# A change to a kernel

A Trainium2 kernel in Tile. Each change is traced through the code before it is run; then its result is given, and at the end why.

## The inputs

From the reference program:

~~~python
D_MODEL = 1024
BATCH = 1
SEQ = 1024
DEPTH = 1
GMLP_WIDTH = 512
GMLP_GROUPS = 8
GMLP_HEAD = GMLP_WIDTH // GMLP_GROUPS
CHUNK = 128
S5_WIDTH = 256
S5_GROUP_CH = 16
S5_GROUPS = S5_WIDTH // S5_GROUP_CH
S5_STATE = 64
P_TOTAL = 2 * GMLP_WIDTH + S5_WIDTH + 2 * D_MODEL
N_EXPERTS = 16
CAPACITY_FACTOR = 2
EXPERT_FF = 2048
EPS = 1e-6
HEAD_DIM = 128
HEADS_PER_GROUP = 4
DILATION_GROUPS = ((128, 1), (512, 4), (2048, 16))
N_GROUPS = 3
ATT_WIDTH = HEADS_PER_GROUP * HEAD_DIM
QKV_WIDTH = N_GROUPS * ATT_WIDTH
BAND_BLOCK = 128
LRU_WIDTH = D_MODEL
LRU_BLOCKS = 16
LRU_BLOCK_DIM = LRU_WIDTH // LRU_BLOCKS
CONV_WIDTH = 4
LRU_C = 8.0
N_BRANCHES = 2
NORM_EPS = 1e-6
NEG_INF = -1e30
SPLIT_SIZES = (QKV_WIDTH, QKV_WIDTH, QKV_WIDTH, ATT_WIDTH, LRU_WIDTH, LRU_WIDTH, N_BRANCHES * D_MODEL)
IN_WIDTH = 3 * QKV_WIDTH + ATT_WIDTH + 2 * LRU_WIDTH + N_BRANCHES * D_MODEL
_drawn_inputs = setup_inputs
def setup_inputs(seed=0):
    out = dict(first_inputs(seed))
    for name, value in second_inputs(seed + 1).items():
        if name != "x":
            out[name + "_2"] = value
    return out
def setup_inputs(seed=0):
    import zlib
    import numpy as np
    out = dict(_drawn_inputs(seed))
    spreads = {}
    factors = {'norm1_g': 3.227,
     'b_gate': 8.0,
     'gmlp_ln_g': 6.155,
     'gmlp_ln_b': 5.856,
     's5_lam_re': 200.0,
     's5_lam_im': 24.304,
     's5_log_dt': 79.424,
     's5_b_re': 149.784,
     's5_b_im': 140.304,
     's5_c_re': 172.504,
     's5_c_im': 107.4,
     's5_b_glu': 23.855,
     'norm2_g': 4.029,
     'final_g': 2.755,
     'b_mod_2': 4.299,
     'g_pre_2': 3.155,
     'conv_b_2': 6.723,
     'b_rg_2': 64.0,
     'b_ig_2': 64.0,
     'g_post_2': 11.455}
    for name, (base, spread) in spreads.items():
        noise = np.random.default_rng([zlib.crc32(name.encode()), seed]).standard_normal(out[name].shape)
        drawn = base * np.exp(spread * noise) if base else spread * noise
        out[name] = __import__('jax').numpy.asarray(drawn.astype(out[name].dtype))
    for name, factor in factors.items():
        out[name] = (out[name] * factor).astype(out[name].dtype)
    return out
~~~

## The kernel

This version passes the check below. Parts that the changes do not touch are left out, as marked.

~~~python
import math
import numpy as np
import concourse.bass as bass
import concourse.tile as tile
from concourse import mybir
from contextlib import ExitStack
F32 = mybir.dt.float32
FR = mybir.dt.float32r
BF = mybir.dt.bfloat16
I32 = mybir.dt.int32
AF = mybir.ActivationFunctionType
OP = mybir.AluOpType
# ... lines 13 to 26 left out
SMW = _lay([("ident", 128), ("anti", 128), ("ones", 128), ("g1", 8), ("bg", 16), ("bs", 8), ("bglu", 2),
            ("lre", 16), ("lim", 16), ("ldt", 16), ("dsk", 16), ("wr", 128), ("own", 16),
# ... lines 29 to 41 left out
def prep(inp):
# ... lines 43 to 53 left out
    def put(n, v):
        c, w = SM[n]
        sm[:v.shape[0], c:c + w] = v
    put("ident", np.eye(128, dtype=f))
    put("anti", np.eye(128, dtype=f)[::-1])
    put("ones", np.ones((128, 128), f))
    put("g1", a["norm1_g"][0].reshape(8, 128).T)
    put("bg", a["b_gate"][0].reshape(16, 128).T)
    put("bs", a["gmlp_b_s"][0].T)
    put("bglu", a["s5_b_glu"][0].reshape(2, 128).T)
    sp = lambda v: v.reshape(2, 8, 128).transpose(2, 0, 1).reshape(128, 16)
    put("lre", sp(a["s5_lam_re"][0]))
    put("lim", sp(a["s5_lam_im"][0]))
    put("ldt", sp(np.repeat(a["s5_log_dt"][0][:, :, None], 64, 2)))
    put("dsk", a["s5_d"][0].T)
    put("wr", a["w_router"][0].reshape(8, 128, 16).transpose(1, 0, 2).reshape(128, 128))
    put("g2c", a["norm2_g"][0].reshape(8, 128).T)
    colv = lambda v: v.reshape(-1, 128).T
    put("cT", colv(a["c_2"][0]))
    put("bsh", colv(a["b_mod_2"][0, :1024]))
    put("bsc", colv(a["b_mod_2"][0, 1024:2048]))
    put("gpre", colv(a["g_pre_2"][0]))
    put("fgc", colv(a["final_g"]))
# ... lines 77 to 90 left out
    put("own", (ee[:, None] == np.arange(16)[None, :]).astype(f))
# ... lines 92 to 131 left out
    o["wsT"] = np.ascontiguousarray(a["gmlp_w_s"][0].transpose(2, 0, 1)).reshape(128, 1024)
# ... lines 133 to 138 left out
class K:
    def __init__(s, tc, ins, ctx):
        s.tc, s.nc, s.i, s.ctx = tc, tc.nc, ins, ctx
        s.pp = ctx.enter_context(tc.tile_pool(name="pp", bufs=8, space=PSUM))
        s.dp = ctx.enter_context(tc.tile_pool(name="dp", bufs=1, space=DRAM))
        s.base = ctx.enter_context(tc.tile_pool(name="base", bufs=1))
        s.pool = s.base
# ... lines 146 to 161 left out
    def t(s, shape, tag, bufs=1, dt=F32, pool=None):
        return (pool or s.pool).tile(shape, dt, name=s.nm(tag), tag=tag, bufs=bufs)
    def g(s, tag, bufs=1, dt=F32, pool=None):
        return s.t([128, 1024], tag, bufs, dt, pool)
    NR, NH = 4, 3
    def a(s, dt=FR):
        return s.t([128, 1024], "A", 16, dt, s.base)
    MW = (1152, 1152, 1152, 1040, 1040, 1040)
    def m(s, q, n=1024, dt=F32):
        return s.t([128, s.MW[q]], f"m{q}", 1, dt, s.base)[:, :n]
    def wraw(s, n=1024):
        return s.t([128, n], "wr", s.NR, pool=s.base)
    def wload(s, src, eng=None):
        raw = s.wraw()
        (eng or s.nc.sync).dma_start(raw, src)
        return raw
    def split(s, raw, hi=None, lo=None, eng=None):
        if hi is None:
            hi = s.g("wh", s.NH, FR, s.base)
            lo = s.g("wl", s.NH, FR, s.base)
# ... lines 182 to 226 left out
    def expm1(s, x, n, new):
        v = s.nc.vector
        xc, k, r, p, e = (new(n) for _ in range(5))
        ki = new(n).bitcast(I32)
# ... lines 231 to 250 left out
class Pair:
    OPS = dict(P1="11", P2="12", P3="s4", P4="22", P5="s1", P6="s2", P7="s3")
    def __init__(s, k, srcs, places, part, done, new=None):
        s.k, s.o, s.part, s.done, s.t = k, places, part, done, None
        s.new = new or (lambda n: k.t([128, 1024 if n == "t12" else 512], n, 2 if n == "p1" else 1))
# ... lines 256 to 258 left out
    def sums(s, eng=None):
        eng = eng or s.k.nc.vector
        s.t = s.new("t12")
# ... lines 262 to 272 left out
    def D(s):
        k = s.k
        s.d = k.g("wh", k.NH, FR, k.base), k.g("wl", k.NH, FR, k.base)
        k.split(s.raw[0][:, 512:], s.d[0][:, :512], s.d[1][:, :512])
    def product(s, p, n, w, o, start):
        for kk in range(4):
# ... lines 279 to 282 left out
    def first(s):
# ... lines 284 to 286 left out
        s.p1 = s.new("p1")
# ... lines 288 to 291 left out
    def rest(s, after):
# ... lines 293 to 295 left out
        u2 = s.new("u2")
# ... lines 297 to 300 left out
        u5 = s.new("u5")
# ... lines 302 to 312 left out
class Mod:
    def __init__(s, k):
        s.k, s.n = k, 0
        c, nc = k.c, k.nc
        s.sc = k.t([128, 8], "msc", pool=k.base)
        nc.scalar.activation(s.sc, c("cT"), AF.Sigmoid)
        nc.vector.tensor_tensor(s.sc, s.sc, c("cT"), op=OP.mult)
        k.gs, k.sh = k.t([128, 8], "mgs", pool=k.base), k.t([128, 8], "msh", pool=k.base)
        k.gpd = k.dp.tile([128, 1024], F32, name="gpd", tag="gpd")
    def step(s, tag):
        k, nc = s.k, s.k.nc
        V = nc.vector
        th, kk = s.n // 8, s.n % 8
        s.n += 1
        raw = k.wload(k.i["w_mod"][kk * 128:(kk + 1) * 128, th * 1024:(th + 1) * 1024])
        if kk == 0:
            s.acc = k.g(tag)
            V.tensor_scalar(s.acc, raw, s.sc[:, 0:1], None, op0=OP.mult)
        else:
            V.scalar_tensor_tensor(s.acc, raw, s.sc[:, kk:kk + 1], s.acc, op0=OP.mult, op1=OP.add)
        if kk < 7:
            return
        c = k.c
        ones = c("ones")
        if th < 2:
            p = k.ps("pb")
            for m in range(8):
                k.mm(p[:, m:m + 1], s.acc[:, m * 128:(m + 1) * 128], ones[:, :1], True, True)
            if th == 0:
                V.tensor_tensor(k.sh, p[:, :8], c("bsh"), op=OP.add)
            else:
                V.tensor_tensor(k.gs, p[:, :8], c("bsc"), op=OP.add)
                V.scalar_tensor_tensor(k.gs, k.gs, 1.0, c("gpre"), op0=OP.add, op1=OP.mult)
                V.tensor_tensor(k.gs, k.gs, c("fgc"), op=OP.mult)
        else:
            gp, bg = k.wraw(), k.wraw()
            for t, n in ((gp, "gpost"), (bg, "bgate2")):
                a = k.i[n]
                nc.sync.dma_start(t, bass.AP(tensor=a.tensor, offset=a.offset, ap=[[0, 128], [1, 1024]]))
            for h in range(2):
                hs = slice(h * 512, h * 512 + 512)
                p = k.ps("pb")
                k.mm(p, ones, s.acc[:, hs], True, True)
                V.tensor_tensor(bg[:, hs], p, bg[:, hs], op=OP.add)
                V.tensor_tensor(gp[:, hs], gp[:, hs], bg[:, hs], op=OP.mult)
            nc.sync.dma_start(k.gpd, gp)
def block2(k, out, dbg=None):
    nc, i, c = k.nc, k.i, k.c
    V, S, SY, GP = nc.vector, nc.scalar, nc.sync, nc.gpsimd
# ... lines 362 to 364 left out
    halves = [slice(0, 512), slice(512, 1024)]
# ... lines 366 to 368 left out
    sq = k.t([128, SQW], "sq", pool=k.base)
# ... lines 370 to 376 left out
        SY.dma_start(t, bass.AP(tensor=a.tensor, offset=a.offset, ap=[[0, 128], [1, 1024]]))
    class Spill:
        def __init__(s, dst):
            s.dst = dst
        def one(s, h, p):
            st = k.t([128, 512], "st", 2)
            S.activation(st, p, AF.Copy)
            SY.dma_start(s.dst[:, halves[h]], st)
        def two(s, h, a, b):
            st = k.t([128, 512], "st", 2)
            V.tensor_tensor(st, a, b, op=ADD)
            SY.dma_start(s.dst[:, halves[h]], st)
    class Keep:
        def __init__(s, dst):
            s.dst = dst
        def one(s, h, p):
            S.activation(s.dst[:, halves[h]], p, AF.Copy)
        def two(s, h, a, b):
            V.tensor_tensor(s.dst[:, halves[h]], a, b, op=ADD)
    class Merge:
        def __init__(s, m, q):
            s.dst, s.gate = yd[m], k.m(q)
            SY.dma_start(s.gate, mgd[8 + m])
            S.activation(s.gate, s.gate, AF.Sigmoid)
        def one(s, h, p):
            st = k.t([128, 512], "st", 2)
            V.tensor_tensor(st, p, s.gate[:, halves[h]], op=MUL)
            SY.dma_start(s.dst[:, halves[h]], st)
        def two(s, h, a, b):
            st = k.t([128, 512], "st", 2)
            V.tensor_tensor(st, a, b, op=ADD)
            V.tensor_tensor(st, st, s.gate[:, halves[h]], op=MUL)
            SY.dma_start(s.dst[:, halves[h]], st)
    hgd = [dram(f"hgd{f}") for f in range(8)]
    hsd = {n: [dram(f"h{n}d{x}") for x in range(2)] for n in ("s1", "s2", "s3", "s4")}
# ... lines 412 to 416 left out
    col = dict(q=Q0, k=K0, v=V0)
    running, pending = [], []
    def tick():
        if running and next(running[0], running) is running:
# ... lines 421 to 441 left out
    def part(n, kk, of=ops):
        sl = slice((kk % 2) * 512, (kk % 2) * 512 + 512)
        return tuple(z[kk // 2][:, sl] for z in of[n])
    def pairs(n):
# ... lines 446 to 449 left out
        return Pair(k, [src for src, _ in cols[n]], [mk for _, mk in cols[n]], lambda x, kk: part(x, kk, ops if n < NI else gops), done)
    lam = cq("lam")
    z8 = lambda: k.t([128, 8], k.nm("sp"), pool=pq)
    ax, s_, s2, pz, mx = z8(), z8(), z8(), z8(), z8()
    m8, p4 = z8(), z8()
    def softplus():
        hold(V.scalar_tensor_tensor(ax, lam, -1.0, lam, op0=MUL, op1=OP.min), 3)
        z, _ = k.expm1(ax, 8, lambda n: z8())
        V.tensor_scalar(s2, z, 2.0, None, op0=ADD)
        V.reciprocal(s2, s2)
        V.tensor_tensor(s_, z, s2, op=MUL)
        V.tensor_tensor(s2, s_, s_, op=MUL)
        V.tensor_scalar(pz, s2, 1.0 / 19, None, op0=MUL)
        for n in (17, 15, 13, 11, 9, 7, 5, 3):
            V.scalar_tensor_tensor(pz, pz, 1.0 / n, s2, op0=ADD, op1=MUL)
# ... lines 465 to 469 left out
    def lru(f, u):
# ... lines 471 to 474 left out
        ws = [tuple(k.t([128, 128], n + q, 1, FR) for q in "hl") for n in ("wrg", "wig")]
        for raw, w in zip((uc, r), ws):
# ... lines 477 to 480 left out
        for j in (1, 2, 3):
            V.scalar_tensor_tensor(uc, u[:, 3 - j:1027 - j], cw[:, j:j + 1], uc, op0=MUL, op1=ADD)
            yield
        if "uc" in dbg:
            SY.dma_start(dbg["uc"][f * 128:(f + 1) * 128, :], uc)
        yield
        uh, ul = k.split(uc, k.m(4, 1024, FR), k.m(3, 1024, FR))
        yield
        P = []
        for wh, wl in ws:
            for hs in halves:
                P.append(k.ps("pb"))
                k.mm3(P[-1], wh, wl, uh[:, hs], ul[:, hs], True, True)
            if not P[2:]:
                yield
        ig, d = k.m(3), k.m(4)
        for p, (b, o, hs) in zip(P, ((b, o, hs) for b, o in (("brg", r), ("big", ig)) for hs in halves)):
            S.activation(o[:, hs], p, AF.Sigmoid, bias=cq(b)[:, fs])
        yield
# ... lines 500 to 503 left out
        yield
        S.activation(r, r, AF.Copy, scale=0.5, bias=0.5)
        V.scalar_tensor_tensor(d, t, 1.0, r, op0=ADD, op1=MUL)
        yield
        V.scalar_tensor_tensor(r, d, -2.0, r, op0=ADD, op1=MUL)
        S.activation(t, t, AF.Sqrt)
        yield
        V.tensor_scalar(d, r, -2.0, -1.0, op0=MUL, op1=ADD)
        yield
# ... lines 513 to 515 left out
        yield
        S.activation(sg, sg, AF.Silu)
        V.tensor_tensor(uc, uc, r, op=MUL)
        yield
# ... lines 520 to 522 left out
        yield
        V.tensor_tensor(r, r, sg, op=MUL)
        SY.dma_start(hgd[f], r)
    def sums():
        lo, hi = halves
        todo = None
        for x in range(5):
            if x < 4:
# ... lines 531 to 533 left out
                yield
            if todo:
                put, g_, r_, t_ = todo
                GP.tensor_tensor(t_[:, lo], g_[:, hi], r_[:, hi], op=ADD)
                put("s1", t_[:, lo])
                GP.tensor_tensor(g_[:, hi], g_[:, lo], g_[:, hi], op=SUB)
                put("s3", g_[:, hi])
                yield
                GP.tensor_tensor(t_[:, hi], t_[:, lo], g_[:, lo], op=SUB)
                put("s2", t_[:, hi])
                GP.tensor_tensor(r_[:, lo], r_[:, lo], t_[:, hi], op=SUB)
                put("s4", r_[:, lo])
                yield
            todo = (lambda n, z, x=x: SY.dma_start(hsd[n][x // 2][:, halves[x % 2]], z)), g, r, t
# ... lines 548 to 557 left out
    class Head:
# ... lines 559 to 567 left out
        def turn_v(s):
            s.v = k.m(3)
            for h in range(2):
# ... lines 571 to 573 left out
                S.activation(s.v[:, halves[h]], p, AF.Copy)
# ... lines 575 to 628 left out
    def attention():
# ... lines 630 to 633 left out
        yield
        yield
        for x in range(len(units) + 1):
# ... lines 637 to 644 left out
            yield
# ... lines 646 to 651 left out
            yield
# ... lines 653 to 658 left out
        for j in range(4):
            R = nxt
            yield
# ... lines 662 to 670 left out
            yield
# ... lines 672 to 678 left out
            for g in range(3):
                V.tensor_tensor(o3[g], o3[g], bc(w[:, g], 2, 128), op=MUL)
                yield
            V.tensor_tensor(o3[0], o3[0], o3[1], op=ADD)
            yield
# ... lines 684 to 686 left out
            yield
            for h, hs in enumerate(halves):
# ... lines 689 to 693 left out
    xs = [k.a(F32) for _ in range(8)]
    def room(n):
        z = [k.g("S", 12, FR) if n in ("s2", "s3", "s4") else k.a() for _ in range(4)]
# ... lines 697 to 705 left out
    y, yh, yl, oh = (k.g("S", 12, dt) for dt in (F32, FR, FR, FR))
# ... lines 707 to 710 left out
    for h, hs in enumerate(halves):
        S.activation(yh[:, hs], Dn[h], AF.Copy, scale=prob)
        V.scalar_tensor_tensor(yl[:, hs], Dn[h], prob, yh[:, hs], op0=MUL, op1=SUB)
    for h, hs in enumerate(halves):
# ... lines 715 to 717 left out
    p0, p1 = pairs(0), pairs(1)
    a2 = [k.g("S", 12) for _ in range(4)]
    for tt in range(4, 8):
        SY.dma_start(xs[tt], k.acc[rows(tt), :])
    F = [k.m(q) for q in range(4)]
# ... lines 723 to 749 left out
    va, vb = (k.t([128, 8], "sq1", 2) for _ in range(2))
    zs = []
    for t4 in range(4):
        for h, hs in enumerate(halves):
# ... lines 754 to 762 left out
    p0.A(GP)
# ... lines 764 to 766 left out
    p0.sums(GP)
    p1.sums(GP)
    a11 = [F[kk][:, :512] for kk in range(4)]
    a12 = [F[kk][:, 512:1024] for kk in range(4)]
    for kk in range(8):
        dst = (a11 + a12)[kk]
# ... lines 773 to 776 left out
    p0.B()
    hold(k.parts[1], 1)
    dg = norms(vb)
    p0.first()
    room("s1")
    room("s2")
    a21 = [z[:, :512] for z in a2]
    a22 = [z[:, 512:] for z in a2]
    s1 = [k.m(4 + kk // 2)[:, :1024] if kk % 2 == 0 else None for kk in range(4)]
    s1 = [s1[kk // 2 * 2][:, (kk % 2) * 512:(kk % 2) * 512 + 512] for kk in range(4)]
    for kk in range(4):
        turned(1, kk, a21[kk], dg)
        turned(1, kk + 4, a22[kk], dg)
        V.tensor_tensor(s1[kk], a21[kk], a22[kk], op=ADD)
        V.tensor_tensor(a21[kk], a11[kk], a21[kk], op=SUB)
        V.tensor_tensor(a11[kk], s1[kk], a11[kk], op=SUB)
        split("s2", kk, a11[kk])
        GP.tensor_tensor(a12[kk], a12[kk], a11[kk], op=SUB)
    p1.first()
    p0.second()
# ... lines 797 to 799 left out
    room("s3")
    p0.C()
    p0.D()
    for n, z in (("s1", s1), ("s3", a21), ("22", a22)):
        for kk in range(4):
            split(n, kk, z[kk])
    room("s4")
    for kk in range(4):
        x = split("s4", kk, a12[kk])
# ... lines 809 to 812 left out
    def gload(n):
        raws[n] = []
        for x in range(2):
# ... lines 816 to 821 left out
            for y, hs in enumerate(halves):
                SY.dma_start(z[:, hs], hgd[(4 if n[1] == "2" else 0) + 2 * x + y][:, halves[n[0] == "2"]])
    def gput(n, then=None):
        z = [k.g("S", 12, FR) if n in ("s2", "s3", "s4") else k.a() for _ in range(4)]
# ... lines 826 to 830 left out
    def gated(js):
        for j in js:
            o, g = k.m((4 + j) % 6), k.wraw()
# ... lines 834 to 841 left out
    late = {(NI - 1, 3): lambda: gput("11", "s1"), (NI - 1, 0): lambda: gput("s2", "s3"), (NI - 1, 1): lambda: gput("12", "s4"),
            (NI - 1, 2): lambda: gput("s1", "22"), (NI - 1, 4): lambda: gput("s3"), (NI, 3): lambda: gput("s4"), (NI, 0): lambda: gput("22"),
            (NP - 2, 0): lambda: gated((0, 1)), (NP - 1, 0): lambda: osplit((0, 1)), (NP - 1, 1): lambda: gated((2, 3)),
            (NP - 1, 2): lambda: osplit((2, 3))}
    pair = [p0, p1]
    for n in range(NP):
        if n > 1:
            if n == NI - 1:
                while running:
                    tick()
                for z in ("11", "s2", "12"):
                    gload(z)
            pair[n].first()
# ... lines 855 to 859 left out
        if n + 1 < NP and n:
            pair.append(pairs(n + 1))
        def after(x):
            if x == 3:
                if n > 1:
                    pair[n].second()
                    pair[n].D()
            elif n + 1 < NP:
                if n or x:
                    (pair[n + 1].A, pair[n + 1].B, pair[n + 1].C)[x]()
# ... lines 870 to 874 left out
        pair[n].rest(after)
# ... lines 876 to 881 left out
    B = lambda dt=FR: k.g("B", 16, dt)
    def fproj(w, nk, xh, xl):
        raw = k.wraw()
        n = nk * 128
        SY.dma_start(raw[:, :n], w)
        wh, wl = k.g("wh", k.NH, FR, k.base), k.g("wl", k.NH, FR, k.base)
        k.split(raw[:, :n], wh[:, :n], wl[:, :n])
        ps = []
        for hs in halves:
            p = k.ps("pa")
            for kk in range(nk):
                cs = slice(kk * 128, kk * 128 + 128)
                k.mm3(p, wh[:, cs], wl[:, cs], xh[kk][:, hs], xl[kk][:, hs], kk == 0, kk == nk - 1)
            ps.append(p)
        return ps
    oh, ol = zip(*O)
    M, wo = [], []
    for m in range(8):
# ... lines 900 to 904 left out
        for h, hs in enumerate(halves):
# ... lines 906 to 916 left out
    for tt in range(8):
# ... lines 918 to 923 left out
        for h, hs in enumerate(halves):
# ... lines 925 to 935 left out
        for h, hs in enumerate(halves):
# ... lines 937 to 940 left out
def block1(k, dbg=None):
    nc, i = k.nc, k.i
    V, S, PE, SY, GP = nc.vector, nc.scalar, nc.tensor, nc.sync, nc.gpsimd
# ... lines 944 to 951 left out
    k.pb = PB.__enter__()
    P1 = k.tc.tile_pool(name="P1", bufs=1)
    k.pool = P1.__enter__()
    w_in, xT = i["w_in"], i["xT"]
    ws_p, xh, xl = [], [], []
    for kk in range(8):
        raw = k.wload(xT[kk * 128:(kk + 1) * 128, :])
        if kk % 4 == 0:
            ws_p.append(k.split(k.wload(w_in[4, kk // 4])))
        h, l = k.a(), k.a()
        S.activation(h, raw, AF.Copy, scale=c("g1")[:, kk:kk + 1])
        V.scalar_tensor_tensor(l, raw, c("g1")[:, kk:kk + 1], h, op0=OP.mult, op1=OP.subtract)
        xh.append(h)
        xl.append(l)
    s5raw = k.g("s5raw")
    SY.dma_start(s5raw, i["s5"])
    pv = [k.split(k.wload(w_in[2, q])) for q in range(2)]
    ps_s = [k.ps("pb") for _ in range(4)]
    for kk in range(8):
        wh, wl = ws_p[kk // 4]
        for j in range(8):
            o = ps_s[j // 2][:, (j % 2) * 256:(j % 2) * 256 + 256]
            sl = slice(j, T, 8)
            cs = slice((kk % 4) * 256, (kk % 4) * 256 + 256)
            k.mm3(o, xh[kk][:, sl], xl[kk][:, sl], wh[:, cs], wl[:, cs], kk == 0 and j % 2 == 0, kk == 7)
    vs = [k.g("U", 4, pool=k.pb) for _ in range(4)]
    def project(c0, hc, pc=None, pair=False):
        pc = pc or [k.split(k.wload(w_in[c0 // 256 + hc, q])) for q in range(2)]
        for tt in range(8):
            if not pair or tt % 2 == 0:
                p = k.ps()
            o = p[:, tt % 2 * 256:tt % 2 * 256 + 256] if pair else p[:, :256]
            for kk in range(8):
                wh, wl = pc[kk // 4]
                cs = slice((kk % 4) * 256, (kk % 4) * 256 + 256)
                sl = slice(tt * 128, tt * 128 + 128)
                k.mm3(o, xh[kk][:, sl], xl[kk][:, sl], wh[:, cs], wl[:, cs], kk == 0, kk == 7)
            yield o, tt, vs[tt // 2][:, (tt % 2) * 512 + hc * 256:(tt % 2) * 512 + hc * 256 + 256]
    ssq = k.t([128, 8], "ssq")
    xpv = i["xp"].rearrange("(c j) d -> c j d", j=8)
    for j in range(8):
        xj = k.m(j % 4)
        SY.dma_start(xj, xpv[:, j, :])
        S.activation(k.m(4 + j % 2), xj, AF.Square, accum_out=ssq[:, j:j + 1])
    V.tensor_scalar(ssq, ssq, 1.0 / D, EPS, op0=OP.mult, op1=OP.add)
    r_p = k.rsqrt(ssq, 8, "rq")
    rd = k.m(4)
    V.tensor_tensor(rd.rearrange("p (c j) -> p c j", j=8), bc(ident, 2, 8), bc(r_p, 1, 128), op=OP.mult)
    r_bc = k.g("r_bc", pool=k.pb)
    for h in range(2):
        p = k.ps("pb")
        k.mm(p, ones, rd[:, h * 512:(h + 1) * 512], start=True, stop=True)
        S.activation(r_bc[:, h * 512:(h + 1) * 512], p, AF.Copy)
    r_t = k.t([128, 8], "r_t", pool=k.pb)
    V.tensor_tensor(rd.rearrange("p (n t) -> p n t", n=8), r_bc.rearrange("p (n t) -> p n t", n=8), bc(ident, 1, 8), op=OP.mult)
    V.tensor_reduce(r_t, rd.rearrange("p (n t) -> p n t", n=8), axis=AX.X, op=OP.add)
    ss = [k.g("s", 2) for _ in range(2)]
    for j in range(8):
        for hf in range(2):
            p = ps_s[j // 2][:, (j % 2) * 256 + hf * 128:(j % 2) * 256 + hf * 128 + 128].rearrange("p (g h) -> p g h", h=16)
            S.activation(ss[hf].rearrange("p (g j h) -> p g j h", g=8, j=8)[:, :, j, :], p, AF.Copy, scale=r_p[:, j:j + 1])
    v0 = list(project(512, 0, pv, True))
    pv = [k.split(k.wload(w_in[3, q])) for q in range(2)]
    if "s" in dbg:
        for hf in range(2):
            SY.dma_start(dbg["s"][:, hf * 1024:(hf + 1) * 1024], ss[hf])
    def put_v(o, tt, d):
        S.activation(d, o, AF.Gelu, scale=r_t[:, tt:tt + 1])
    def put_u(o, tt, d):
        t = k.t([128, 512], "gt", 2)[:, :256]
        S.activation(t, o, AF.Gelu, scale=r_t[:, tt:tt + 1])
        V.tensor_tensor(d, d, t, op=OP.mult)
    halves = [slice(0, 512), slice(512, 1024)]
    sd = {(n, kk): k.dp.tile([128, 1024], F32, name=f"{n}x{kk}", tag=f"{n}x{kk}") for n in ("s1", "s2", "s3", "s4") for kk in range(4)}
    def combine(kk):
        x = [k.wload(xT[f * 128:(f + 1) * 128, :]) for f in (kk, kk + 4)]
        for z, f in zip(x, (kk, kk + 4)):
            S.activation(z, z, AF.Copy, scale=c("g1")[:, f:f + 1])
        a11, a21, a12, s1 = (z[:, h] for z in x for h in halves)
        V.tensor_tensor(s1, a21, s1, op=OP.add)
        V.tensor_tensor(a21, a11, a21, op=OP.subtract)
        V.tensor_tensor(a11, s1, a11, op=OP.subtract)
        V.tensor_tensor(a12, a12, a11, op=OP.subtract)
        for n, z in (("s2", a11), ("s1", s1), ("s3", a21), ("s4", a12)):
            t = k.t([128, 1024], "wr", k.NR, FR, k.base)
            k.split(z, *(t[:, h] for h in halves))
            SY.dma_start(sd[n, kk], t.bitcast(F32))
    gd = [k.dp.tile([128, 1024], F32, name=f"gd{m}", tag=f"gd{m}") for m in range(16)]
    def gate(m):
        wh, wl = k.split(k.wload(i["w_ing"][m, 0]))
        for nh in range(2):
            p = k.ps()
            gt = k.t([128, 512], "gt", 2)
            ns = slice(nh * 512, nh * 512 + 512)
            for kk in range(8):
                cs = slice(kk * 128, kk * 128 + 128)
                k.mm3(p, wh[:, cs], wl[:, cs], xh[kk][:, ns], xl[kk][:, ns], kk == 0, kk == 7)
            V.tensor_tensor(gt, p, r_bc[:, ns], op=OP.mult)
            S.activation(gt, gt, AF.Sigmoid, bias=c("bg")[:, m:m + 1])
            SY.dma_start(gd[m][:, ns], gt)
    def layernorm(n):
        v = vs[n // 2][:, (n % 2) * 512:(n % 2) * 512 + 512]
        st = k.t([128, 6], "bst", 2)
        ag = k.t([128, 2], "bag", 2)
        V.bn_stats(st, v)
        V.bn_aggr(ag, st)
        ve = k.t([128, 1], "bve", 2)
        V.tensor_scalar(ve, ag[:, 1:2], EPS, None, op0=OP.add)
        rs = k.rsqrt(ve, 1, "bn")
        V.tensor_scalar(v, v, ag[:, 0:1], rs, op0=OP.subtract, op1=OP.mult)
        V.tensor_tensor(v, v, ln[:, :512], op=OP.mult)
        V.tensor_tensor(v, v, ln[:, 512:], op=OP.add)
    def spatial(g):
        p = k.ps()
        vg = lambda q: vs[q].rearrange("p (n c) -> p n c", n=2)[:, :, g * 64:(g + 1) * 64]
        for q in range(4):
            k.mm(p[:, q * 128:(q + 1) * 128], wsT[:, g * 128:(g + 1) * 128], vg(q), start=True, stop=True)
        for q in range(4):
            S.activation(vg(q), p[:, q * 128:(q + 1) * 128].rearrange("p (n c) -> p n c", n=2), AF.Identity, bias=c("bs")[:, g:g + 1])
    gen = s5(k, s5raw, ss)
    next(gen)
    wsT, ln = k.g("wsT"), k.g("ln")
    for a in v0:
        put_v(*a)
    for a in project(512, 1, pv):
        put_v(*a)
    SY.dma_start(wsT, i["wsT"])
    for q, n in enumerate(("lng", "lnb")):
# ... lines 1080 to 1102 stand in the diff
    mod = Mod(k)
    class Gate:
        def __init__(s, m):
            s.m = m
        def put(s, h, gt, p):
            V.tensor_tensor(gt, p, r_bc[:, halves[h]], op=OP.mult)
            S.activation(gt, gt, AF.Sigmoid, bias=c("bg")[:, s.m:s.m + 1])
            SY.dma_start(gd[s.m][:, halves[h]], gt)
        def one(s, h, p):
            s.put(h, k.t([128, 512], "gt", 2), p)
        def two(s, h, a, b):
            gt = k.t([128, 512], "gt", 2)
# ... lines 1115 to 1129 stand in the diff
        f, h = {"11": (kk, 0), "12": (kk + 4, 0), "22": (kk + 4, 1), "s4": (kk, 1)}[n]
        return xh[f][:, halves[h]], xl[f][:, halves[h]]
    places = lambda m: [lambda: Gate(m), lambda: Gate(m + 1)]
    pairs = [None] * 16
    def pair(m):
        def new(n):
# ... lines 1136 to 1142 stand in the diff
    p0 = pairs[8]
    p0.A()
# ... lines 1145 to 1150 stand in the diff
        if m > 8:
            pairs[m].first()
        if m < 14:
            pair(m + 2)
        def after(x):
            if x == 3:
                if m > 8:
                    pairs[m].second()
                    pairs[m].D()
            elif m < 14:
                (pairs[m + 2].A, pairs[m + 2].B, pairs[m + 2].C)[x]()
            if m > 8:
                mod.step("ln")
        pairs[m].rest(after)
        for _ in range(2 if 8 < m < 14 else 0):
            mod.step("ln")
    if "y5" in dbg:
        for hf in range(2):
            SY.dma_start(dbg["y5"][hf * 128:(hf + 1) * 128, :], yT[hf])
    P1.__exit__(None, None, None)
    raw = k.wraw()
    SY.dma_start(raw[:, :SRW], i["sr"])
    S.activation(sr, raw[:, :SRW], AF.Copy)
    k.same, k.later, k.before, k.slots, k.cj = (sr[:, SR[n][0]:SR[n][0] + SR[n][1]] for n in ("same", "later", "before", "slots", "cj"))
    P2 = k.tc.tile_pool(name="P2", bufs=1)
    k.pool = P2.__enter__()
    yh, yl = [], []
    for hf in range(2):
        h, l = k.split(yT[hf], k.m(2 * hf, 1024, FR), k.m(2 * hf + 1, 1024, FR))
        yh.append(h)
        yl.append(l)
    wg = k.wraw()
    SY.dma_start(wg[:, :512], i["w_glu"][0, 0])
    wgh, wgl = k.g("wh", k.NH, FR, k.base), k.g("wl", k.NH, FR, k.base)
    k.split(wg[:, :512], wgh[:, :512], wgl[:, :512])
    bh, bl = [], []
    for m in range(2):
        sg = k.m(4 + m)
        for nh in range(2):
            p = k.ps()
            ns = slice(nh * 512, nh * 512 + 512)
            for kk in range(2):
                cs = slice(kk * 256 + m * 128, kk * 256 + m * 128 + 128)
                k.mm3(p, wgh[:, cs], wgl[:, cs], yh[kk][:, ns], yl[kk][:, ns], kk == 0, kk == 1)
            S.activation(sg[:, ns], p, AF.Sigmoid, bias=c("bglu")[:, m:m + 1])
        V.tensor_tensor(sg, sg, yT[m], op=OP.mult)
        if "br_b" in dbg:
            SY.dma_start(dbg["br_b"][m * 128:(m + 1) * 128, :], sg)
        h, l = k.split(sg, *((k.g("bb", 2, FR), k.g("bb", 2, FR)) if m == 0 else (k.g("r_bc", 1, FR, k.pb), k.g("yT", 2, FR, k.pb))))
        bh.append(h)
        bl.append(l)
    ah, al = [], []
    for m in range(4):
        h, l = k.g("ab", 8, FR), k.g("ab", 8, FR)
        for nh in range(2):
            p = k.ps("pb")
            for n in range(4 * nh, 4 * nh + 4):
                k.tr(p[:, (n % 4) * 128:(n % 4) * 128 + 128], vs[n // 2][:, (n % 2) * 512 + m * 128:(n % 2) * 512 + m * 128 + 128], ident)
            ns = slice(nh * 512, nh * 512 + 512)
            S.activation(h[:, ns], p, AF.Copy)
            V.tensor_tensor(l[:, ns], p, h[:, ns], op=OP.subtract)
        ah.append(h)
        al.append(l)
    mt = [[(k.a(), k.a()) for _ in range(2)] for _ in range(4)]
    for m in range(8):
        raw = k.wraw()
        SY.dma_start(raw[:, :768], i["w_ups"][m, 0])
        wh, wl = k.g("wh", k.NH, FR, k.base), k.g("wl", k.NH, FR, k.base)
        k.split(raw[:, :768], wh[:, :768], wl[:, :768])
        ga, gb = k.m(2 * (m % 2)), k.m(2 * (m % 2) + 1)
        SY.dma_start(ga, gd[m])
        SY.dma_start(gb, gd[8 + m])
        for nh in range(2):
            ns = slice(nh * 512, nh * 512 + 512)
            pa, pb = k.ps(), k.ps()
            for kk in range(4):
                cs = slice(kk * 128, kk * 128 + 128)
                k.mm3(pa, wh[:, cs], wl[:, cs], ah[kk][:, ns], al[kk][:, ns], kk == 0, kk == 3)
            for kk in range(2):
                cs = slice(512 + kk * 128, 512 + kk * 128 + 128)
                k.mm3(pb, wh[:, cs], wl[:, cs], bh[kk][:, ns], bl[kk][:, ns], kk == 0, kk == 1)
            V.tensor_tensor(ga[:, ns], pa, ga[:, ns], op=OP.mult)
            V.tensor_tensor(gb[:, ns], pb, gb[:, ns], op=OP.mult)
        V.tensor_tensor(ga, ga, gb, op=OP.add)
        if "merged" in dbg:
            SY.dma_start(dbg["merged"][m * 128:(m + 1) * 128, :], ga)
        for q in range(4):
            h, l = (z.rearrange("p (m j c) -> p m j c", m=4, j=2)[:, m % 4] for z in mt[q][m // 4])
            k.split(ga.rearrange("p (c j) -> p j c", j=8)[:, 2 * q:2 * q + 2, :], h, l)
    P2.__exit__(None, None, None)
    PB.__exit__(None, None, None)
    P3 = k.tc.tile_pool(name="P3", bufs=1)
    k.pool = P3.__enter__()
    wo = [k.split(k.wload(i["w_out"][q * 128:(q + 1) * 128, :]), *((k.g("wo", 12, FR), k.g("wo", 12, FR)) if q > 1 else ())) for q in range(8)]
    rt = Router(k)
    accv = k.acc.rearrange("(c j) d -> c j d", j=8)
    for j in range(8):
        xj = k.wload(xpv[:, j, :])
# ... lines 1249 to 1260 left out
        for _ in range(2 if j < 4 else 0):
            mod.step("ln")
# ... lines 1263 to 1265 left out
class Router:
    def __init__(s, k):
# ... lines 1268 to 1275 left out
        s.w = k.t([128, 128], "rw", pool=k.base)
        nc.vector.tensor_tensor(s.w.rearrange("p (k e) -> p k e", k=8), c("wr").rearrange("p (k e) -> p k e", k=8), bc(c("g2c"), 2, 16), op=OP.mult)
        s.P = k.t([128, 8, 16], "P", pool=k.base)
        s.rows = k.m(3)
        s.work = k.m(4)
    def tile(s, j, x1):
# ... lines 1282 to 1284 left out
        b = k.base
# ... lines 1286 to 1300 left out
        for kk in range(8):
# ... lines 1302 to 1334 left out
    def turned(s, b, c0, n):
# ... lines 1336 to 1339 left out
        t = k.t([128, 64], "rv", 2, pool=k.base)[:, :m]
# ... lines 1341 to 1371 left out
    def finish(s):
# ... lines 1373 to 1375 left out
        b = k.base
# ... lines 1377 to 1387 left out
        gt, ge, cnt = wk[:, :128], wb[:, :128], k.t([128, 2], "rcn", pool=b)
        V.tensor_scalar(gt, p[:, :128], tt, 0.0, op0=OP.is_gt, op1=OP.add, accum_out=cnt[:, 0:1])
# ... lines 1390 to 1404 left out
        V.scalar_tensor_tensor(sel, sel, 0.0, gt, op0=OP.add, op1=OP.add, accum_out=cnt[:, 1:2])
# ... lines 1406 to 1412 left out
        st = k.t([128, 128], "slotT", 1, BF, k.base)
        V.tensor_scalar(st, p[:, :128], -1.0, None, op0=OP.add)
        return st
def s5(k, raw, ss):
    nc, c = k.nc, k.c
    V, S, PE, SY = nc.vector, nc.scalar, nc.tensor, nc.sync
# ... lines 1419 to 1426 left out
    dt, _ = k.expm1(c("ldt"), 16, t16)
# ... lines 1428 to 1433 left out
    kk, r = t16(), t16()
    MAG = 12582912.0
    V.tensor_scalar(kk, th, 1.0 / (2 * math.pi), MAG, op0=MUL, op1=ADD)
    V.tensor_scalar(kk, kk, MAG, None, op0=SUB)
# ... lines 1438 to 1455 left out
    n2, wr, wi = t16(), t16(), t16()
# ... lines 1457 to 1465 left out
    cdiv(wr, mr, li, c("lre"), c("lim"), ADD)
# ... lines 1467 to 1488 left out
    tt(t2_, B[:, 0], W(wr), MUL)
    tt(t3_, B[:, 0], W(wi), MUL)
    tt(B[:, 0], t2_, t_, SUB)
    tt(t_, B[:, 1], W(wr), MUL)
    tt(B[:, 1], t3_, t_, ADD)
    def cmul(*many):
        for step in range(6):
            for (dr, di), (ar, ai), (br, bi), (t0, t1) in many:
                if step == 0:
                    tt(dr, ar, br, MUL)
                elif step == 1:
                    tt(t0, ai, bi, MUL)
                elif step == 2:
                    tt(di, ar, bi, MUL)
                elif step == 3:
                    tt(t1, ai, br, MUL)
                elif step == 4:
# ... lines 1506 to 1508 left out
    yT = k.yT = []
    for qd in range(4):
        yield
        p0 = 2 * qd
        def col(a):
            return a.rearrange("p (e q) -> p e q", e=2)[:, :, p0:p0 + 2]
# ... lines 1515 to 1517 left out
        bq = lambda v, r: v[:, r].rearrange("p (e q) h -> p e q h", e=2)[:, :, p0:p0 + 2]
# ... lines 1519 to 1540 left out
        ET = []
        for r in range(2):
            p = k.ps("pb", 4)
            for e in range(2):
                for q in range(2):
                    k.tr(p[:, (2 * e + q) * 128:(2 * e + q) * 128 + 128], BL[r][:, e, q].rearrange("p n h -> p (n h)"), ident)
            E = k.t([128, 516], f"s5E{r}")[:, :512]
            S.activation(E, p, AF.Copy)
            ET.append(E)
        dd = k.t([16, 4, 16], "s5D")
        tt(dd, bc(ident[:16, :16], 1, 4), bc(c("dsk")[:16, 4 * qd:4 * qd + 4], 2, 16), MUL)
        M = k.g("s5M")
        Mv = M.rearrange("p (e g n) -> p e g n", e=2, g=4)
        for e in range(2):
            KK = k.m(5)[:16, :960].rearrange("p (g n) -> p g n", g=4)
            nc.gpsimd.memset(KK[:, :, :112], 0.0)
            p = k.ps("pb", 4)
            for q in range(2):
                for r in range(2):
                    k.mm(p[:16, q * 256:(q + 1) * 256], BL[r][:, e, q, 7 - 7 * e, :], CB[r][:, e, q, :, :128], start=(r == 0), stop=(r == 1))
            S.activation(KK[:, :, 112:], p[:16, :].rearrange("p (g n) -> p g n", g=4), AF.Copy)
            if e == 0:
                tt(KK[:, :, 112:128], KK[:, :, 112:128], dd, ADD)
            for j in range(8):
                o = 16 * (j if e else 7 - j)
                SY.dma_start(Mv[16 * j:16 * j + 16, e], KK[:, :, o:o + 128])
        rot = k.g("s5rot")
        rv = [rot[:, r * 512:(r + 1) * 512].rearrange("p (e q c) -> p e q c", e=2, q=2) for r in range(2)]
        V.memset(rv[0][:, :, :, 0:1], 1.0)
        V.memset(rv[1][:, :, :, 0:1], 0.0)
        m = 1
        while m < 128:
            tv = [tm[:, r * 512:r * 512 + 4 * m].rearrange("p (e q c) -> p e q c", e=2, q=2) for r in range(2)]
            cmul(([v[:, :, :, m:2 * m] for v in rv], [v[:, :, :, :m] for v in rv], [bc(col(a), 3, m) for a in U[8 * m]], tv))
            m *= 2
        dk = bc(col(ea[:, 16:]), 3, 128)
        hf, g0 = qd // 2, 4 * (qd % 2)
        Uq = k.m(5)
        for e in range(2):
            p = k.ps("pb", 4)
            for g in range(4):
                a = ss[hf][:, (g0 + g) * 128:(g0 + g) * 128 + 128]
                if e == 0:
                    k.tr(p[:, g * 128:(g + 1) * 128], a, ident)
                else:
                    k.mm(p[:, g * 128:(g + 1) * 128], a, anti, start=True, stop=True)
            S.activation(Uq[:, e * 512:(e + 1) * 512], p, AF.Copy)
        X = []
        for r in range(2):
            p = k.ps("pb", 4)
            for e in range(2):
                for q in range(2):
                    for gl in range(2):
                        d = 2 * e + q
                        k.mm(p[gl * 64:gl * 64 + 64, d * 128:d * 128 + 128], ET[r][:, d * 128 + gl * 64:d * 128 + gl * 64 + 64],
                                  Uq[:, e * 512 + (2 * q + gl) * 128:e * 512 + (2 * q + gl) * 128 + 128], start=True, stop=True)
            X.append(p)
        rr, ri = rot[:, :512], rot[:, 512:]
        Z = k.m(3)
        W_ = k.m(2, 1152)
        zr, zi = Z[:, :512], Z[:, 512:]
        tv, tw = tm[:, :512], tm[:, 512:]
        tt(zr, X[0], rr, MUL)
        tt(tv, X[1], ri, MUL)
        tt(zi, X[1], rr, MUL)
        tt(tw, X[0], ri, MUL)
        tt(zr, zr, tv, ADD)
        tt(zi, zi, tw, SUB)
        wr_, wi_ = W_[:, :512], W_[:, 512:1024]
        for d in range(4):
            ds = slice(128 * d, 128 * d + 128)
            for w_, z_ in ((wr_, zr), (wi_, zi)):
                V.tensor_tensor_scan(out=w_[:, ds], data0=dk[:, d // 2, d % 2], data1=z_[:, ds], initial=0.0, op0=MUL, op1=ADD)
        St = [k.t([128, 516], f"s5E{r}").rearrange("p (d c) -> p d c", d=4) for r in range(2)]
        v3 = lambda a: a.rearrange("p (d c) -> p d c", d=4)
        for r in range(2):
            nc.gpsimd.memset(St[r][:, :, 0:1], 0.0)
        tt(St[0][:, :, 1:], v3(wr_), v3(rr), MUL)
        tt(v3(tv), v3(wi_), v3(ri), MUL)
        tt(St[1][:, :, 1:], v3(wr_), v3(ri), MUL)
# ... lines 1621 to 1626 stand in the diff
            for q in range(2):
                for r in range(2):
                    k.mm(p[:, q * 256:(q + 1) * 256], St[r][:, 2 * e + q, 0:128], CB[r][:, e, q, :, 16:], start=(r == 0), stop=False)
                for gl in range(2):
                    g = 2 * q + gl
                    k.mm(p[:, g * 128:(g + 1) * 128], Uq[:, e * 512 + g * 128:e * 512 + g * 128 + 128], Mv[:, e, g, :], start=False, stop=(gl == 1))
            ov = oq[:, e * 512:(e + 1) * 512].rearrange("p (j g h) -> p g j h", j=8, g=4)
            S.activation(ov, p.rearrange("p (g j h) -> p g j h", g=4, j=8), AF.Copy)
        if qd % 2 == 0:
            yt = k.g("yT", 2, pool=k.pb)
            yT.append(yt)
        rows = slice((qd % 2) * 64, (qd % 2) * 64 + 64)
        yv = yt.rearrange("p (c j) -> p j c", j=8)
        for jh in range(2):
            p = k.ps("pb", 4)
            for j in range(4 * jh, 4 * jh + 4):
                o = p[rows, (j % 4) * 128:(j % 4) * 128 + 128]
                k.mm(o, oq[:, j * 64:j * 64 + 64], ident, start=True, stop=False)
                k.mm(o, oq[:, 512 + (7 - j) * 64:512 + (7 - j) * 64 + 64], anti, start=False, stop=True)
            S.activation(yv[rows, 4 * jh:4 * jh + 4, :], p[rows, :].rearrange("p (j c) -> p j c", j=4), AF.Gelu)
    yield
def moe(k, dbg=None):
    nc, i, c = k.nc, k.i, k.c
    V, S, SY, GP = nc.vector, nc.scalar, nc.sync, nc.gpsimd
    dbg = dbg or {}
    ident = c("ident")
    PM = k.tc.tile_pool(name="PM", bufs=1)
    k.pool = PM.__enter__()
    NE, NF = 16, 2048
    cnt = [0]
    turns = ["A"] * 16 + ["wr"] * 4 + ["mr"] * 4
    first = ["A"] * 16 + ["th", "tl"] + ["wr"] * 4 + ["mr"] * 4 + [5, 4]
    MH = 3
    def piece(src):
        n = cnt[0]
        cnt[0] += 1
        q = first[n] if n < len(first) else turns[(n - len(first)) % len(turns)]
        raw = (k.a(F32) if q == "A" else k.wraw() if q == "wr" else k.g("mr", 4) if q == "mr"
               else k.m(q) if q in range(6) else k.g(q))
        if len(first) + 3 <= n < len(first) + 6:
            x = GP.dma_start(raw, src)
            k.tc.add_manual_dep(x.ins, k.rows.ins.name, ORDER, reason="the rows first")
        else:
            SY.dma_start(raw, src)
        h, l = (k.g("wh", k.NH, FR, k.base), k.g("wl", k.NH, FR, k.base)) if n % 2 == 0 else (k.g("mh", MH, FR), k.g("ml", MH, FR))
        a = S.activation(h, raw, AF.Copy)
        if n < 6:
            k.tc.add_manual_dep(a.ins, k.route.ins.name, ORDER, reason="routing first")
        (GP if n < 6 else V).tensor_tensor(l, raw, h, op=OP.subtract)
        return h, l
    def gather(e):
        oh = k.t([128, 8, 128], "oh", 1, BF)
        sl = k.slotT.rearrange("p (j e) -> p j e", j=8)[:, :, e]
        x = V.tensor_tensor(oh, bc(k.slots, 1, 8), bc(sl, 2, 128), op=OP.is_equal)
        if e == 1:
            k.tc.add_manual_dep(x.ins, k.first.ins.name, ORDER, reason="the first expert first")
        p = k.ps("pb")
        cj = k.cj.rearrange("p (j t) -> p j t", t=2)
        for j in range(8):
            k.mm(p[:, :2], oh[:, j, :], cj[:, j, :], j == 0, j == 7)
        a = k.t([128, 1], "ixa", 2)
        ix = k.t([128, 1], "ix", 3, I32) if e < NE - 1 else k.t([128, 1], "lix", 1, I32, k.base)
        S.activation(a, p[:, 0:1], AF.Copy, scale=8.0)
        x = V.tensor_tensor(ix, a, p[:, 1:2], op=OP.add)
        if e == 0:
            k.first = x
        if e == NE - 1:
            k.token = k.t([128, 1], "token", pool=k.base)
            V.tensor_tensor(k.token, a, p[:, 1:2], op=OP.add)
        xs = k.m(e % 2, 1040)
        x = GP.indirect_dma_start(out=xs, out_offset=None, in_=k.h2[:, :],
                                  in_offset=bass.IndirectOffsetOnAxis(ap=ix[:, :1], axis=0))
        if e == 0:
            k.rows = x
        return ix, xs
    def transposed(src, tag, bufs):
        h, l = k.g(tag + "h", bufs, FR), k.g(tag + "l", bufs, FR)
        for q in range(2):
            p = k.ps("pb")
            for m in range(4):
# ... lines 1707 to 1712 left out
        for kk in range(8):
# ... lines 1714 to 1724 left out
    def gate(u):
        e, h = units[u]
        G[u] = [k.ps("pa") for _ in range(2)]
        product(lambda kk: i["w_gate"][e, h, kk], X[e][2], True, True, G[u])
    def up(u):
# ... lines 1730 to 1733 left out
        P = [k.ps("pa") for _ in range(2)]
# ... lines 1735 to 1738 left out
    def down(u, tag="t"):
        e, h = units[u]
        x = transposed(hid[u], tag, 1 if tag == "t" else 2)
        if h == 0:
            Dn[e] = [k.ps("pb") for _ in range(2)]
        product(lambda kk: i["w_down"][e, h * 1024 + kk * 128:h * 1024 + kk * 128 + 128, :], x, h == 0, h == 1, Dn[e])
        if h == 1:
            ix, xs, _ = X[e]
# ... lines 1747 to 1756 left out
    gate(0)
    n = len(units)
    for u in range(n - 1):
# ... lines 1760 to 1765 left out
        gate(u + 1)
# ... lines 1767 to 1791 left out
~~~

## The check

Each version is built for the chip and then run in the instruction-level simulator with its race detector on. The run must end, and the outputs must be finite and agree with the reference within bounds. A version can fail by a data race, a semaphore race, a deadlock, NaN or inf, wrong values, a read of memory that it has not written, or a refusal by the build. The simulator fills memory that was never written with NaN and refuses most reads of bytes that still belong to an earlier tile. Tile gives a tile its slot at its first write; tiles of one tag take their slots in the order in which the code first writes them, while other ready work may be reordered; a deadlock over slots is found when the kernel is built.

## Change 1, to the kernel above

~~~diff
--- before.py
+++ after.py
@@ -1080,23 +1080,23 @@
         a = i[n]
         SY.dma_start(ln[:, q * 512:(q + 1) * 512], bass.AP(tensor=a.tensor, offset=a.offset, ap=[[0, 128], [1, 512]]))
     next(gen)
+    combine(0)
     for m in range(4):
         gate(m)
         layernorm(2 * m)
         layernorm(2 * m + 1)
     next(gen)
+    combine(1)
     for m in range(4, 7):
         gate(m)
-        combine(m - 4)
     for g in range(8):
         spatial(g)
     next(gen)
-    combine(3)
+    combine(2)
     for hc in range(2):
         for a in project(0, hc):
             put_u(*a)
     next(gen)
-    yT = k.yT
     if "br_a" in dbg:
         for q in range(4):
             SY.dma_start(dbg["br_a"].rearrange("(n t) c -> t n c", t=128)[:, 2 * q:2 * q + 2, :], vs[q].rearrange("p (n c) -> p n c", n=2))
@@ -1115,15 +1115,7 @@
             V.tensor_tensor(gt, a, b, op=OP.add)
             s.put(h, gt, gt)
     gate(7)
-    spare = dict(s2=[k.g(n, b, FR) for n, b in (("s", 2), ("s", 2), ("s5raw", 1), ("s5M", 1))],
-                 s1=[k.m(q, 1024, FR) for q in range(4)],
-                 s3=[k.g("s5rot", 1, FR), k.g("wsT", 1, FR), k.m(4, 1024, FR), k.m(5, 1024, FR)])
-    for n in ("s2", "s1", "s3"):
-        for kk in range(4):
-            SY.dma_start(spare[n][kk].bitcast(F32), sd[n, kk])
-    for kk in range(4):
-        for z, h in zip((xh, xl), halves):
-            SY.dma_start(z[kk][:, halves[1]].bitcast(F32), sd["s4", kk][:, h])
+    spare = {}
     def part(n, kk):
         if n in spare:
             return tuple(spare[n][kk][:, h] for h in halves)
@@ -1136,7 +1128,7 @@
             if n == "u2":
                 return pairs[m].p1
             if n == "p1":
-                return k.t([128, 516], f"s5E{m // 2 % 2}")[:, :512]
+                return k.g("ln")[:, :512] if m == 8 else k.t([128, 516], f"s5E{m // 2 % 2}")[:, :512]
             return k.t([128, 512], "gt", 2) if n == "u5" else k.g("s5t")
         pairs[m] = Pair(k, [i["w_ing"][m, 0], i["w_ing"][m + 1, 0]], places(m), part, lambda n: None, new)
     pair(8)
@@ -1145,6 +1137,17 @@
     p0.B()
     p0.first()
     p0.second()
+    next(gen)
+    yT = k.yT
+    spare.update(s2=[k.g(n, b, FR) for n, b in (("s", 2), ("s", 2), ("s5raw", 1), ("s5M", 1))],
+                 s1=[k.m(q, 1024, FR) for q in range(4)],
+                 s3=[k.g("s5rot", 1, FR), k.g("wsT", 1, FR), k.m(4, 1024, FR), k.m(5, 1024, FR)])
+    for n in ("s2", "s1", "s3"):
+        for kk in range(4):
+            SY.dma_start(spare[n][kk].bitcast(F32), sd[n, kk])
+    for kk in range(4):
+        for z, h in zip((xh, xl), halves):
+            SY.dma_start(z[kk][:, halves[1]].bitcast(F32), sd["s4", kk][:, h])
     p0.C()
     p0.D()
     for m in range(8, 16, 2):
@@ -1621,6 +1624,8 @@
         tt(v3(tw), v3(wi_), v3(rr), MUL)
         tt(St[0][:, :, 1:], St[0][:, :, 1:], v3(tv), SUB)
         tt(St[1][:, :, 1:], St[1][:, :, 1:], v3(tw), ADD)
+        if qd == 3:
+            yield
         oq = k.m(3)
         for e in range(2):
             p = k.ps("pb", 4)
~~~

### Trace

1. Inventory of the diff.
- Hunk 1: `combine(0)` goes before the first `gate` loop, `combine(1)` goes after the next `next(gen)`, and `combine(m - 4)` leaves the loop over 4..6. `combine(3)` becomes `combine(2)`, and `yT = k.yT` moves. Touched: tag "wr", and DRAM tiles `sd[n, kk]`.
- Hunk 2: the `spare` tiles and their DMA loads go, leaving `spare = {}`. Touched: tags "s", "s5raw", "s5M", m0..m5, "s5rot", "wsT", and the right halves of `xh`/`xl`.
- Hunk 3: `p1` of pair 8 is now the "ln" tile instead of "s5E0".
- Hunk 4: after `p0.second()` come a `next(gen)`, `yT`, and the `spare` tiles with their loads.
- Hunk 5: a new `yield` in `s5` at qd == 3, before `oq = k.m(3)`.

2. Generator count. `s5` yields at the start of qd 0, 1, 2 and 3, then at the new point, then at the end, which is six stops. The calls are: after `gen = s5(...)`, after the ln loads, after the gates 0..3, after `spatial`, after `project(0, hc)`, and after `p0.second()`. That is six. The fifth now stops in the middle of qd 3 and the sixth finishes it. No output of `s5` is skipped. `yT` is the list bound by `yT = k.yT = []` before the loop, so binding it later is harmless; its readers are the "y5" dump and the code after P1.

3. Which `s5` tiles stay live over the new stop? The code after it reads `St` (tags s5E0, s5E1), `Uq` (m5), `CB` (tag in left-out lines), `Mv` (s5M), `ident` and `anti`. It writes `oq` (m3) and `yt`. Does anything between stops five and six claim those tags?
- `gate(7)` uses wr, wh, wl, gt and PSUM.
- `Mod(k)` uses msc, mgs, msh.
- Pair 8 uses `k.g("s5t")` for its sums, and wh/wl.
- `part` for "11" and "12" reads `xh`/`xl`.
None of these printed lines names m0..m5, s5M or s5E. The bodies of `Pair.A` and `B` are left out. `tm` is last used in the ADD and SUB lines before the yield, so even a shared "s5t" would do no harm through `tm`.

4. Why "ln" for `p1`? The old `s5E{m // 2 % 2}` at m = 8 is s5E0, which now holds `St[0]`. The first write of `p1` would wait for `St[0]` to be released, and its readers are issued later, so the new tag avoids that wait. The old `ln` is read only by `layernorm(0..7)`, all inside the loop over m = 0..3. The new tile is [128, 1024] F32 with the first 512 columns used, the same shape as before. `u2` of pair 8 returns the same `p1`, and is used in `pairs[8].rest`. The next claim on "ln" is `mod.step("ln")`, guarded by `m > 8`, thus after `rest` of pair 8. Pair 10 takes s5E1 and pair 12 takes s5E0, both after stop six. This place holds.

5. Is `spare` needed before it is filled? `part` tests `if n in spare`, and otherwise indexes a dict with only "11", "12", "22", "s4". Asking for "s2" while `spare` is empty would be a KeyError. `first` and `second` are left out. The operands named by `OPS` are P1 = "11" and P2 = "12". The lines that would show what `second` multiplies are not printed, so this stays open and carries no verdict. `spare` is a closure name updated in place with `spare.update`, so later calls see it.

6. The left blocks of `xh`/`xl`. "s4" is loaded to `z[kk][:, halves[1]]` for kk = 0..3, over the right half of blocks 0..3. `gate(7)` reads all of `xh` before that, in program order, and Tile adds the WAR waits. "11" reads f = kk with half 0, and "12" reads f = kk + 4, half 0. Neither is what the s4 load overwrites. Moving the load later only relaxes this.

7. Who writes `sd`? It has sixteen DRAM tiles: n in s1, s2, s3, s4 and kk in 0..3, each with its own tag `f"{n}x{kk}"`. The only writer is `SY.dma_start(sd[n, kk], t.bitcast(F32))` inside `combine(kk)`.
- Before the change: the loop `for m in range(4, 7)` gives `combine(0)`, `combine(1)`, `combine(2)`, and then `combine(3)`, so all four indices.
- After the change: `combine(0)`, `combine(1)`, `combine(2)`, and nothing more in hunk 1.
Is a fourth call in another hunk or in a gap?

8. Hunk 1 has 23 new lines by its header, and the printed new lines count to 23. Hunk 2 starts at 1115 on both sides, so nothing was added between them. The lines from `mod = Mod(k)` to `gt = ...` are printed and have no call. Hunk 2 removes nine lines and adds one, hence 1136 to 1128; hunk 3 is neutral, 1145 to 1137; hunk 4 adds eleven and removes none, giving 1621 to 1624. Hunk 4 shows its eleven lines, with no `combine`. `combine` is local to `block1`, and the rest of its relevant body is printed without a call. So `combine(3)` is gone.

9. Who reads index 3? Hunk 4 has `for n in ("s2", "s1", "s3"): for kk in range(4): SY.dma_start(spare[n][kk].bitcast(F32), sd[n, kk])`.
- First trips: `sd["s2", 0]`, `sd["s2", 1]`, `sd["s2", 2]`, all written.
- Fourth trip: `sd["s2", 3]` into the "s5M" tile, which no instruction has written.
- The same holds for `sd["s1", 3]` and `sd["s3", 3]`.
- Last: `sd["s4", 3][:, h]` into `xh[3]` and `xl[3]`.
Each is a DMA read of a DRAM tile of 128 x 1024 fp32 with no writer. No wait can help, since there is no producer. If execution reached the products, NaN would flow into P3, P5, P6 and P7 and on into the gates, but the reads come first.

10. Remaining places. `combine(0)` earlier needs two wr slots for `x` and up to two more for `t`, out of `NR` = 4. That is the same demand as before, with reads of `t` ending in its DMA. `xT` and `c("g1")` are inputs available from the start. The PSUM of `second` is issued before the "pb" tiles of stop six, and no printed line leaves a group open there.

11. Ranking. The missing `combine(3)` is certain on every schedule, as four DRAM tiles are read and never written. The forecast is a failure by a read of never-written memory, met at the load of `sd["s2", 3]`. A refusal at build for a tile without a writer is the nearest alternative, and NaN is its consequence if the read is let through.

Verdict before the run: it reads memory that it has not written, or goes out of bounds (chance of passing: 3 in 100).

### Result

The version produced NaN or inf.

~~~text
NonfiniteError: s4x3_645 has 65536 nan elements, 100%
~~~

## Trying a fix

Steps 7 to 9 already found this fault: `combine(3)` is gone, so no line writes `sd["s4", 3]`. The message's `s4x3` is that tile's name; its 65536 elements are 128 x 512, one half read as `sd["s4", kk][:, h]`. The missing call must return before these loads.

~~~diff
--- before.py
+++ after.py
@@ -1098,4 +1098,5 @@
             put_u(*a)
     next(gen)
+    combine(3)
     if "br_a" in dbg:
         for q in range(4):
~~~

With `combine(3)` after the fifth `next(gen)`, all sixteen tiles of `sd` are written before hunk 4 loads them, and Tile orders each load behind its write. The call takes "wr" slots as the other three do and uses no PSUM. The build had accepted the slots around the sixth `next(gen)`. A wrong value that the NaN hid, through a left-out line of `s5` or `Pair`, is the remaining risk, and a small one. Chance of passing: 90 in 100.

The patched version passed the check.

The pass confirms that index 3 of `sd` was the only fault this check could see; the patched version was not run on a chip. The patch cures it: the four tiles get their writer ahead of the loads, and nothing of the change is given up. Beside `combine(2)`, or anywhere before the loads of the fourth hunk, would likely serve too. The new stop in `s5` and the move of `p1` to "ln" passed only together with the rest.

## Why change 1 failed

The rule comes from the code: a DRAM tile needs a writer before its read, and no wait can stand in for a missing producer. Before the change, the three trips of `combine(m - 4)` and the separate `combine(3)` gave every index its writer ahead of the `spare` loads. A chip would be harmed too (not run), since whatever bytes lie there would enter the gate products.

The trace in hindsight. The forecast of a failure was right, but the verdict named a read of unwritten memory, and the run reported it as NaN or inf. Steps 7 to 9 decided it, and they hold. Step 11 is false in "met at the load of `sd["s2", 3]`": the message names `s4x3`. That this load was reported ahead of the `spare` loads is likely because their targets were held longer than the halves of `xh`/`xl`; no printed line proves it.

The failing run settles that the build accepts a DRAM tile without a writer. It also settles step 5: the pair's `first` and `second` run while the code is being built, so a request for "s2" from the empty `spare` would have stopped the build with a KeyError. The pass of the patched version answers the doubts of steps 3 and 10 about tags and PSUM as far as this check sees.

To carry over. When unrolled or looped producer calls are redistributed, list the indices written after the change and compare them with every index the consumer loop reads, here 0 to 3 for `sd`.
